# A change to a kernel

A Trainium2 kernel in raw Bass. Each change is traced through the code before it is run; then its result is given, and at the end why.

## The inputs

From the reference program:

~~~python
D_MODEL = 1024
BATCH = 1
SEQ = 1024
DEPTH = 1
MEM_LEN = 256
N_MLSTM_HEADS = 4
MLSTM_HEAD_DIM = 128
MLSTM_WIDTH = N_MLSTM_HEADS * MLSTM_HEAD_DIM
CONV_WIDTH = 4
MLSTM_CHUNK = 128
N_DIFF_HEADS = 4
DIFF_QK_DIM = 64
DIFF_V_DIM = 2 * DIFF_QK_DIM
DIFF_WIDTH = N_DIFF_HEADS * DIFF_V_DIM
Q_BLOCK = 128
N_MEM_HEADS = 4
MEM_HEAD_DIM = 128
MEM_WIDTH = N_MEM_HEADS * MEM_HEAD_DIM
MIX_WIDTH = MLSTM_WIDTH + DIFF_WIDTH + MEM_WIDTH
IN_WIDTHS = (MLSTM_WIDTH, MLSTM_WIDTH, MLSTM_WIDTH,
             2 * N_DIFF_HEADS * DIFF_QK_DIM, 2 * N_DIFF_HEADS * DIFF_QK_DIM, DIFF_WIDTH, DIFF_WIDTH,
             MEM_WIDTH, MEM_WIDTH)
IN_WIDTH = 4608
NORM_EPS = 1e-6
_first_inputs = first_inputs
_narrow_inputs = first_inputs
CHUNK = 64
LEFT_CHUNKS = 8
BAND = (LEFT_CHUNKS + 1) * CHUNK
ATT_HEADS = 8
ATT_HEAD_DIM = 64
ATT_WIDTH = ATT_HEADS * ATT_HEAD_DIM
MAX_REL_DIST = 128
SGU_CHUNK = 128
SGU_GROUPS = 4
SGU_WIDTH = 512
SGU_GROUP_DIM = SGU_WIDTH // SGU_GROUPS
def setup_inputs(seed=0):
    out = dict(first_inputs(seed))
    for name, value in second_inputs(seed + 1).items():
        if name != "x":
            out[name + "_2"] = value
    for name, value in third_inputs(seed + 2).items():
        if name != "x":
            out[name + "_3"] = value
    return out
def setup_inputs(seed=0):
    import zlib
    import numpy as np
    out = dict(_drawn_inputs(seed))
    spreads = {}
    factors = {}
    for name, (base, spread) in spreads.items():
        noise = np.random.default_rng([zlib.crc32(name.encode()), seed]).standard_normal(out[name].shape)
        drawn = base * np.exp(spread * noise) if base else spread * noise
        out[name] = __import__('jax').numpy.asarray(drawn.astype(out[name].dtype))
    for name, factor in factors.items():
        out[name] = (out[name] * factor).astype(out[name].dtype)
    return out
~~~

## The kernel

This version passes the check below. Parts that the changes do not touch are left out, as marked.

~~~python
import math
from contextlib import ExitStack
import concourse.bass as bass
from concourse import mybir
from concourse.alu_op_type import AluOpType as ALU
F32 = mybir.dt.float32
F32R = mybir.dt.float32r
ACT = mybir.ActivationFunctionType
AX = mybir.AxisListType.X
P = 128
D = 1024
KB = D // P
# ... lines 13 to 17 left out
TILES = 16
# ... lines 19 to 29 left out
META = 16
LW = T + META
# ... lines 32 to 45 left out
    def feature(name, w, col, outs, ks=range(KB)):
        add(name, [(w, k, col + o) for o in range(outs) for k in ks], outs // 2)
    def token(name, w, col, outs, quads=2):
# ... lines 49 to 89 left out
    at = 0
# ... lines 91 to 101 left out
class Line:
    def __init__(self, eng, sem):
        self.eng, self.sem, self.n = eng, sem, 0
# ... lines 105 to 108 left out
    def wait(self, n=None):
        self.eng.wait_ge(self.sem, self.n if n is None else n)
def wait(eng, sem, n):
    if isinstance(n, int) and n <= 0:
        return
    eng.wait_ge(sem, n)
def up(base, loop):
    return base if loop is None else loop[0] * loop[1] + base
BLOCKS = (1,2,3,)
def build(nc, xT, memT, stream, params, wqkv, sgu, bias2, lru_w, metaT, outT, o_scr, h_scr, blocks=(1, 2, 3)):
    TL, WH = plan(blocks)
    NSLOT = len(TL) // TILES
    with ExitStack() as ctx:
        sems = {}
        LATER = {"cc_first": ("c_scores", 8), "cc_hi": ("c_exp", 8), "cc_inv_kept": ("c_nm", 8), "cc_lo": ("c_p", 8),
                 "cc_moved": ("c_pt", 8), "cc_rdiag": ("c_ptk", 8), "cc_root": ("c_o", 8), "cc_rroot": ("c_oc", 8),
                 "cc_diag": ("ht_ready", 8), "cc_spread": ("pre_done", 8), "cc_var": ("hn_done", 8), "h3_done": ("d_ot", 8),
                 "h3_loaded0": ("x_again0", 16), "h3_loaded1": ("x_again1", 16), "l_diag": ("d_od", 8),
# ... lines 127 to 133 stand in the diff
            if n > 0:
                eng.wait_ge(*L(name, n))
        def S(name):
            if name in LATER:
                name = LATER[name][0]
            if name not in sems:
                sems[name] = ctx.enter_context(nc.semaphore(name))
            return sems[name]
        base = -(-nc.sbuf_base // 32) * 32
        def at(name, offset, shape, dt=F32):
            return nc.alloc_sbuf_tensor_at(name, shape, dt, offset=base + offset)
        ps = ctx.enter_context(nc.psum_tensor("ps", [P, 8 * BANK], F32))
        RAW = at("raw", 0, [P, 2, TILES, P])
        WHI = at("whi", 16384, [P, 2, TILES, P], F32R)
        WLO = at("wlo", 32768, [P, 2, TILES, P], F32R)
        X = 49152
        XHI = at("xhi", X, [P, KB, T], F32R)
        XLO = at("xlo", X + 32768, [P, KB, T], F32R)
        C = X + 66560
        PAR = at("par", C, [P, NPARAM])
        A = C + 8512
# ... lines 155 to 162 left out
        NCOL = small("norm_columns", [P, KB])
# ... lines 164 to 166 left out
        def half(quad, ob):
            c = QUAD * (quad % 2) + 2 * BANK * ob
            return ps[:, c:c + 2 * BANK]
        def free(quad):
            return S(f"quad_free{quad % 2}")
        def freed(quad, ob, loop=None):
# ... lines 173 to 185 stand in the diff
            return N
        def of(N, step, n):
            return S("norm_" + step), N["before"][step] + n
        def norm_square(act, N, b):
            if b >= 2:
                act.wait_ge(*of(N, "add", b - 1))
            dst = N["acc"][:, :] if b == 0 else N["sq"][:, b % 2, :]
            nc.scalar.activation(dst, N["src"](b), ACT.Square).then_inc(S("norm_sq"), 1)
        def norm_add(dve, N, b):
            if b == 0:
                return
            dve.wait_ge(*of(N, "sq", b + 1))
            if b >= 2:
                dve.wait_ge(*of(N, "add", b - 1))
            nc.vector.tensor_tensor(N["acc"][:, :], N["acc"][:, :], N["sq"][:, b % 2, :], ALU.add)\
                .then_inc(S("norm_add"), 1)
# ... lines 202 to 212 stand in the diff
                mm = nc.tensor.matmul(ps[:, N["bank"] + c:N["bank"] + c + w], ONES[0:rows, :], N["diag"][0:rows, c:c + w],
                                      start=True, stop=True)
            mm.then_inc(S("norm_inv"), 1)
        def norm_root(act, N):
            act.wait_ge(*of(N, "sum", 1))
# ... lines 218 to 224 stand in the diff
            dve.wait_ge(*of(N, "recip", 1))
            nc.vector.tensor_tensor(N["diag"][0:rows, :].rearrange("p (j t) -> p j t", j=tiles),
# ... lines 227 to 232 stand in the diff
            inv = norm_inv(dve, N)
            for b in range(N["nb"] + 1):
                if b < N["nb"]:
                    dst = N["out"](b) if N["out"] else N["sq"][:, b % 2, :]
                    if not N["out"] and b >= 2:
                        dve.wait_ge(*of(N, "lo", b - 1))
                    nc.vector.scalar_tensor_tensor(dst, N["src"](b), N["gain"](b), inv, ALU.mult, ALU.mult)\
                        .then_inc(S("norm_x"), 1)
                if following and b >= 1:
                    norm_add(dve, following, b - 1)
                if b >= 1 and not N["out"]:
# ... lines 244 to 249 stand in the diff
                nc.scalar.activation(N["hi"](b), N["sq"][:, b % 2, :], ACT.Copy).then_inc(S("norm_hi"), 1)
        def slot_start(pe, slot, loop):
            pe.wait_ge(split_done, up(slot + 1, loop))
        def quad_start(pe, quad, loop=None):
            n = 2 * (quad // 2)
# ... lines 255 to 261 stand in the diff
                q = quad + o // o_per_quad
                if o % o_per_quad == 0:
                    quad_start(pe, q, qloop)
                c0 = QUAD * (q % 2) + 2 * BANK * (o % o_per_quad)
                for n, k in enumerate(ks):
                    if before and (o, n) in before:
                        before[o, n]()
                    s, r = slot + t // TILES, (slot + t // TILES) % 2
                    first = t % TILES == 0
                    if first:
# ... lines 272 to 277 stand in the diff
                            mm = nc.tensor.matmul(ps[:, c0 + c:c0 + c + width], w, x(k, a, width),
                                                  start=(n == 0 and m == 0), stop=(n == len(ks) - 1 and m == 2))
# ... lines 280 to 285 stand in the diff
        def down_tiles(pe, where, n, ready, sloop, qloop):
            slot, quad = where
            order = [(o, k) for o in range(4) for k in range(n - 1)] + [(o, n - 1) for o in range(4)]
            order += [(o, k) for o in range(4, 8) for k in range(n)]
            for o, k in order:
                q = quad + o // 2
                if k == 0 and o % 2 == 0:
                    quad_start(pe, q, qloop)
# ... lines 294 to 296 left out
                first = t % TILES == 0
                if first:
                    slot_start(pe, s, sloop)
                if o == 0:
                    pe.wait_ge(*ready(k))
                w_hi, w_lo = WHI[:, r, t % TILES, :], WLO[:, r, t % TILES, :]
                for m, (w, x) in enumerate(((w_hi, hhi), (w_hi, hlo), (w_lo, hhi))):
                    for a, c in ((0, 0), (HALF, BANK)):
# ... lines 305 to 308 left out
                        first = False
                if k == n - 1 and o % 2 == 1:
                    mm.then_inc(quad_ready, 1)
        def token_tiles(pe, where, xhi, xlo, nt=NT):
            slot, quad = where
            for i in range(2):
# ... lines 315 to 317 left out
                first = s > 0
                for tt in range(nt):
# ... lines 320 to 323 left out
                    for kk in range(4):
# ... lines 325 to 327 left out
                        for m, (x, w) in enumerate(((xhi, w_hi), (xhi, w_lo), (xlo, w_hi))):
# ... lines 329 to 332 left out
                            first = False
                    if i == 1 and (tt % 4 == 3 or tt == nt - 1):
                        mm.then_inc(quad_ready, 1)
        xhi = lambda k, a, w: XHI[:, k, a:a + w]
        xlo = lambda k, a, w: XLO[:, k, a:a + w]
# ... lines 338 to 376 left out
        if 1 in blocks:
            XS = at("x_in", A, [P, KB, T])
            NRM1 = norm_set("n1", lambda b: XS[:, b, :], T, lambda b: par("norm_g", b), A + 32768, WH["x_m"][1],
                            hi=lambda b: XHI[:, b, :], lo=lambda b: XLO[:, b, :])
            PR = at("pre", A, [P, 12, T])
            XCV = PR[:, 0:4, :]
            QT = at("q_t", A + 16384, [P, H1, T])
            KT = at("k_t", A + 32768, [P, H1, T])
# ... lines 385 to 408 left out
            GD = small("g_d", [P, 4])
# ... lines 410 to 424 left out
            MXH = at("mem_hi", A + 57344, [P, KB, MEM], F32R)
            MXL = at("mem_lo", A + 65536, [P, KB, MEM], F32R)
            MS = at("mem_in", A + 73728, [P, KB, MEM])
            NRMM = norm_set("nm", lambda b: MS[:, b, :], MEM, lambda b: par("mem_norm_g", b), A + 81920, WH["mem_k"][1],
                            hi=lambda b: MXH[:, b, :], lo=lambda b: MXL[:, b, :])
# ... lines 430 to 456 left out
        def pe_block1(pe):
# ... lines 458 to 464 left out
            for n in range(13):
# ... lines 466 to 476 left out
                if n >= 1:
                    m = n - 1
                    src = KT[:, m % 2, :] if m < 4 else (QT if m < 8 else KT)[:, m % 4, :]
# ... lines 480 to 544 left out
            last = WH["v_d"][1] + 1
# ... lines 546 to 595 left out
            last = WH["q_c"][1] + 1
# ... lines 597 to 626 left out
        def act_block1(act):
# ... lines 628 to 735 left out
            for g in range(2 * H1):
                act.wait_ge(S("d_ot"), g + 1)
                c = BANK * (6 + g % 2)
                nc.scalar.activation(PR[:, 4 + g // 2, HALF * (g % 2):HALF * (g % 2 + 1)], ps[:, c:c + BANK], ACT.Copy,
                                     scale=GD[:, g // 2:g // 2 + 1]).then_inc(S("d_od"), 1)
# ... lines 741 to 792 left out
        def dve_block1(dve):
# ... lines 794 to 978 left out
            for zb in range(13):
                if zb < 12:
                    q = q0 + zb // 2
                    dve.wait_ge(free(q), freed(q, zb % 2))
# ... lines 983 to 988 left out
            for zb in range(8, 12):
                dve.wait_ge(S("y_hi"), zb + 1)
                nc_v.tensor_tensor(YL[:, zb, :], PR[:, zb, :], YHC[:, zb - 8, :].bitcast(F32), ALU.subtract)\
                    .then_inc(S("y_lo"), 1)
            for b in range(KB):
                q = WH["out_1"][1] + b // 2
                dve.wait_ge(quad_ready, q + 1)
                dve.wait_ge(S(f"x_again{b // 2}"), 16)
                nc_v.tensor_tensor(HX[:, b, :], HX[:, b, :], half(q, b % 2), ALU.add).then_inc(free(q), 1)
                if b >= 1:
                    norm_add(dve, NRMF, b - 1)
            norm_add(dve, NRMF, KB - 1)
            norm_apply(dve, NRMF, NRM2 if 2 in blocks else None)
        HH = at("hidden_hi", A + 49152, [P, 4, T], F32R)
        HL = at("hidden_lo", A + 65536, [P, 4, T], F32R)
        FA = at("ff_act", A + 32768, [P, 2, T])
# ... lines 1005 to 1046 stand in the diff
            for b in range(KB):
                q = down_quad + b // 2
                dve.wait_ge(quad_ready, up(q + 1, ql))
                nc.vector.tensor_tensor(stream_tile[:, b, :], stream_tile[:, b, :], half(q, b % 2), ALU.add).then_inc(free(q), 1)
                if N and b >= 1:
                    norm_add(dve, N, b - 1)
            if N:
                norm_add(dve, N, KB - 1)
        def layer(k):
# ... lines 1056 to 1080 stand in the diff
        if 2 in blocks:
            NRM2 = norm_set("n2", lambda b: H[:, b, :], T, lambda b: par("norm_mix_2", b), A + 32768, WH["q_2"][1],
                            hi=lambda b: XHI[:, b, :], lo=lambda b: XLO[:, b, :])
# ... lines 1084 to 1102 left out
            SL = at("sgu_lo", A + 32768, [P, 4, T], F32R)
            TMG = at("merge_tmp", A + 81920, [P, T])
            ST2 = small("stats_2", [P, NT, 6])
# ... lines 1106 to 1112 stand in the diff
            shi, slo = (lambda k, a, w: SH[:, k, a:a + w]), (lambda k, a, w: SL[:, k, a:a + w])
            STEPS2 = [(j, h) for j in range(NT) for h in range(HEADS2)]
            FULL2 = FF2 // 4
# ... lines 1116 to 1118 left out
        def pe_block2(pe):
            norm_sum(pe, NRM2)
            feature_tiles(pe, WH["q_2"], 4, range(KB), xhi, xlo, ready=lambda n: of(NRM2, "lo", n + 1))
            feature_tiles(pe, WH["k_2"], 4, range(KB), xhi, xlo)
            token_tiles(pe, WH["v_2"], xhi, xlo)
            last = WH["v_2"][1] + 1
            quad_start(pe, last + 1)
# ... lines 1126 to 1167 left out
            for pair in range(2):
                feature_tiles(pe, WH[f"gate_0{pair}"], 4, range(KB), xhi, xlo)
                feature_tiles(pe, WH[f"branch_0{pair}"], 4, range(4), ahi, alo,
                              ready=(lambda n: (S("att_lo"), n + 1)) if pair == 0 else None)
            token_tiles(pe, WH["vs_2"], xhi, xlo)
            feature_tiles(pe, WH["u_2"], 4, range(KB), xhi, xlo)
            last = WH["u_2"][1] + 1
            quad_start(pe, last + 1)
            quad_start(pe, last + 2)
# ... lines 1177 to 1183 left out
            pe.wait_ge(S("sgu_v"), 8)
            for pair in range(2):
# ... lines 1186 to 1195 stand in the diff
                for b in range(KB):
                    act.dma_start(H[:, b, :], xT[P * b:P * (b + 1), :]).then_inc(S("h_in"), 16)
                act.wait_ge(S("h_in"), 16 * KB)
                act.wait_ge(S("par_loaded"), 16)
            for b in range(KB):
                if 1 in blocks:
                    act.wait_ge(*of(NRMF, "x", b + 1))
# ... lines 1203 to 1206 left out
            norm_hi(act, NRM2)
            act.wait_ge(S("bias_loaded"), 16)
            nc.scalar.activation(BIAS[:, :, :], BIAS[:, :, :], ACT.Copy, scale=-1.0).then_inc(S("bias_turned"), 1)
            act.wait_ge(S("h_spilled"), 16)
            for name, dst, scale in (("q_2", Q2, -(64.0 ** -0.5)), ("k_2", K2, 1.0)):
                q0 = WH[name][1]
                for b in range(4):
                    q = q0 + b // 2
                    act.wait_ge(quad_ready, q + 1)
                    nc.scalar.activation(dst[:, b, :], half(q, b % 2), ACT.Copy, scale=scale).then_inc(free(q), 1)
            q0 = WH["v_2"][1]
            for s in range(2):
                act.wait_ge(quad_ready, q0 + s + 1)
                for ob in range(2):
                    nc.scalar.activation(V2[:, 4 * s + 2 * ob:4 * s + 2 * ob + 2, :],
                                         half(q0 + s, ob).rearrange("p (t c) -> p t c", t=2), ACT.Copy).then_inc(free(q0 + s), 1)
            n_steps = len(STEPS2)
            for i in range(n_steps + 2):
                if i >= 2:
# ... lines 1226 to 1229 left out
                    nc.scalar.activation(PT2[:, s % 3, 0:n], ps[:, 4 * BANK:4 * BANK + n], ACT.Copy).then_inc(S("a_ptk"), 1)
# ... lines 1231 to 1239 left out
            def gates(branch, pair):
                q0 = WH[f"gate_{branch}{pair}"][1]
                for b in range(4):
                    q = q0 + b // 2
                    act.wait_ge(quad_ready, q + 1)
                    if pair:
                        before = WH[f"branch_{branch}0"][1] + b // 2
                        act.wait_ge(free(before), freed(before, b % 2))
# ... lines 1248 to 1253 left out
            for q in range(WH["branch_01"][1], WH["branch_01"][1] + 2):
                act.wait_ge(free(q), freed(q, 1))
            act.dma_start(SGW[:, :], sgu[:, 0:1024]).then_inc(S("sgu_loaded"), 16)
            act.dma_start(SGN[:, :], sgu[:, 1024:2048]).then_inc(S("sgu_loaded"), 16)
            for s in range(2):
                act.wait_ge(quad_ready, q0 + s + 1)
# ... lines 1260 to 1266 left out
            for b in range(4):
                q = q0 + b // 2
                act.wait_ge(quad_ready, q + 1)
                nc.scalar.activation(U2[:, b, :], half(q, b % 2), ACT.Gelu_apprx_tanh).then_inc(free(q), 1)
            for g in range(4):
# ... lines 1272 to 1274 left out
                nc.scalar.activation(SH[:, g, :], U2[:, g, :], ACT.Copy).then_inc(S("sgu_hi_done"), 1)
            gates(1, 0)
            gates(1, 1)
            for q in range(WH["branch_11"][1], WH["branch_11"][1] + 2):
                act.wait_ge(free(q), freed(q, 1))
            act.dma_start(H2[:, :, :], h_scr.rearrange("(b p) t -> p b t", p=P)).then_inc(S("h2_loaded"), 16)
            for b in range(KB):
                act.wait_ge(S("merged"), b + 1)
                nc.scalar.activation(XHI[:, b, :], MG[:, b, :], ACT.Copy).then_inc(S("mg_hi"), 1)
            for b in range(KB):
# ... lines 1285 to 1294 stand in the diff
                act.wait_ge(free(q), freed(q, b % 2))
                norm_square(act, NRMO, b)
            norm_root(act, NRMO)
        def dve_block2(dve):
            v = Line(dve, S("dve_line2"))
            dve.wait_ge(S("par_loaded"), 16)
            if 1 not in blocks:
                for b in range(KB):
                    norm_add(dve, NRM2, b)
            norm_apply(dve, NRM2)
# ... lines 1305 to 1359 left out
            for tt in range(NT):
                x = VS[:, tt, :]
                nc.vector.tensor_scalar(x, x, MV2[:, tt, 0:1], MV2[:, tt, 1:2], ALU.subtract, ALU.mult).then_inc(S("vn"), 1)
# ... lines 1363 to 1367 left out
            for g in range(4):
                dve.wait_ge(S("mixed"), g + 1)
                dve.wait_ge(free(uq + g // 2), freed(uq + g // 2, g % 2))
# ... lines 1371 to 1377 left out
            for g in range(4):
                dve.wait_ge(S("sgu_hi_done"), g + 1)
                nc.vector.tensor_tensor(SL[:, g, :], U2[:, g, :], SH[:, g, :].bitcast(F32), ALU.subtract)\
# ... lines 1381 to 1383 left out
            for b in range(KB):
                dve.wait_ge(S("mg_hi"), b + 1)
                nc.vector.tensor_tensor(XLO[:, b, :], MG[:, b, :], XHI[:, b, :].bitcast(F32), ALU.subtract).then_inc(S("mg_lo"), 1)
            dve.wait_ge(S("h2_loaded"), 16)
            for b in range(KB):
# ... lines 1389 to 1400 stand in the diff
            MT = at("meta", A + 49152, [P, KB, META])
            XH3 = at("xhi3", X, [P, KB, LW], F32R)
            XL3 = at("xlo3", X + 33280, [P, KB, LW], F32R)
            FIRST3 = WH[PAIRS3[0][0]][1]
            NRM3M = norm_set("n3m", lambda b: MT[:, b, :], META, lambda b: par("norm_mix_g_3", b), A + 49664, FIRST3,
                             hi=lambda b: XH3[:, b, 0:META], lo=lambda b: XL3[:, b, 0:META])
            NRM3 = norm_set("n3", lambda b: H2I[:, b, :], T, lambda b: par("norm_mix_g_3", b), A + 32768, FIRST3,
                            hi=lambda b: XH3[:, b, META:LW], lo=lambda b: XL3[:, b, META:LW])
# ... lines 1409 to 1429 left out
            THIRDS = ((0, 348), (348, 346), (694, 346))
            LCOL = small("lru_columns", [P, NT])
            MCOL = small("cc_mean_columns", [P, NT])
            VCOL = small("cc_var_columns", [P, NT])
# ... lines 1434 to 1440 stand in the diff
                     for name, _ in PAIRS3 for n in range(2)]
            QUAD3 = {("l" if k == "g" and i >= 12 else k, b): FIRST3 + i for i, (k, b) in enumerate(TRIOS)}
            MINE, OTHER = QUAD * (WH["out_3b"][1] % 2), QUAD * ((WH["out_3b"][1] + 1) % 2)
# ... lines 1444 to 1450 left out
        def pe_out(pe, name, o, ready=None):
# ... lines 1452 to 1459 left out
            for k in range(KB):
                if ready:
                    pe.wait_ge(*ready(k))
# ... lines 1463 to 1469 left out
            mm.then_inc(quad_ready, 1)
# ... lines 1471 to 1478 left out
        def pe_block3(pe):
# ... lines 1480 to 1503 left out
            last = QUAD3["l", 3]
# ... lines 1505 to 1536 left out
            def lru_half(o, between=None):
                c0 = MINE + 2 * BANK * (o % 2)
                wait_later(pe, "lh_kept", o - 1)
                for k in range(4):
# ... lines 1541 to 1544 left out
                    first = t % TILES == 0
# ... lines 1546 to 1550 left out
                    for m, (w, x) in enumerate(((w_hi, xhi), (w_hi, xlo), (w_lo, xhi))):
                        for a in (0, HALF):
# ... lines 1553 to 1556 left out
                            first = False
# ... lines 1558 to 1562 left out
            def cc_columns():
                pe.wait_ge(*L("cc_rows", 2))
                columns(32, OTHER)
                columns(0, OTHER + BANK).then_inc(S("cc_cols"), 1)
# ... lines 1567 to 1582 left out
            def rms_columns():
                pe.wait_ge(*L("cc_rroot", 1))
                columns(0, OTHER + 2 * BANK).then_inc(S("r_cols"), 1)
# ... lines 1586 to 1595 stand in the diff
                for b in range(KB):
                    act.dma_start(H2I[:, b, :], xT[P * b:P * (b + 1), :]).then_inc(S("h2_in"), 16)
                act.wait_ge(S("h2_in"), 16 * KB)
                act.wait_ge(S("par_loaded"), 16)
            else:
                act.wait_ge(*of(NRMO, "sum", 1))
# ... lines 1602 to 1607 left out
            norm_hi(act, NRM3M)
            for b in range(KB):
                if 2 in blocks:
                    act.wait_ge(*of(NRMO, "x", b + 1))
# ... lines 1612 to 1617 left out
            nc.scalar.activation(NCT[:, :], NCT[:, :], ACT.Exp, scale=-1.0).then_inc(S("rate_a"), 1)
# ... lines 1619 to 1621 left out
            def keep(kind, b, dst, pad, func):
                q = QUAD3[kind, b]
                act.wait_ge(quad_ready, q + 1)
                c, w, rest = 3 * BANK * (q % 2), THIRDS[0][1], THIRDS[1][1]
# ... lines 1626 to 1641 left out
            def long_first(b):
                act.wait_ge(S("c_gated"), b + 1)
                nc.scalar.activation(CCO[:, b, :], CC[:, b, META:META + T], ACT.Identity, bias=par("cc_conv_b_3", b),
                                     scale=par("cc_conv_w_3", b)).then_inc(S("cc_first"), 1)
            def short_first(b):
# ... lines 1647 to 1649 left out
                nc.scalar.activation(TX[:, :], XL_[:, b, 0:LW], ACT.Identity, bias=par("lru_conv_b_3", b),
                                     scale=par("lru_conv_w_3", b)).then_inc(S("l_first"), 1)
# ... lines 1652 to 1721 left out
            for b in range(4):
                act.wait_ge(*L("l_scaled", b + 1))
                nc.scalar.activation(XHI[:, b, :], YLW[:, b, META:LW], ACT.Copy).then_inc(S("l_hi"), 1)
            act.wait_ge(*L("l_lo", 4))
            act.dma_start(HL3[1][:, :, :], h_blocks[:, 4:8, :]).then_inc(S("h3_loaded1"), 16)
            def keep_half(o):
                act.wait_ge(*L("lh_ready", o + 1))
                c0 = MINE + 2 * BANK * (o % 2)
                nc.scalar.activation(HL3[o // 4][:, o % 4, :], ps[:, c0:c0 + T], ACT.Copy).then_inc(S("lh_kept"), 1)
# ... lines 1731 to 1736 left out
            for row in (32, 0):
                nc.scalar.activation(ROWS3[row:row + 1, :], ps[row:row + 1, OTHER + 2 * BANK:OTHER + 2 * BANK + T], ACT.Copy)\
                    .then_inc(S("cc_rows"), 1)
# ... lines 1740 to 1743 left out
            for b in range(4):
                act.wait_ge(*L("cc_moved", 2 * (b + 1)))
                nc.scalar.activation(CCO[:, b, :], CCO[:, b, :], ACT.Silu, bias=par("cc_ln_b_3", b),
                                     scale=par("cc_ln_g_3", b)).then_inc(S("cc_silu"), 1)
                act.wait_ge(S("cc_silu"), b + 1)
                nc.scalar.activation(XHI[:, 4 + b, :], CCO[:, b, :], ACT.Copy, scale=par("out_norm_cc_g_3", b))\
# ... lines 1750 to 1753 left out
                square(8 + b, CCO[:, b, :])
            act.wait_ge(*L("m_sum", 12))
            nc.scalar.activation(ROWS3[0:1, :], ps[0:1, OTHER:OTHER + T], ACT.Sqrt, bias=EPSC[0:1, :], scale=1.0 / (4 * P))\
                .then_inc(S("cc_rroot"), 1)
            act.wait_ge(S("cc_inv"), 1)
            nc.scalar.activation(INVC[:, :], ps[:, OTHER + 2 * BANK:OTHER + 2 * BANK + T], ACT.Copy).then_inc(S("cc_inv_kept"), 1)
# ... lines 1760 to 1769 stand in the diff
                act.wait_ge(free(q), freed(q, b % 2))
                norm_square(act, NRME, b)
            norm_root(act, NRME)
        def dve_block3(dve):
            v = Line(dve, S("dve_line3"))
            dve.wait_ge(S("par_loaded"), 16)
            for b in range(KB):
                norm_add(dve, NRM3M, b)
            norm_apply(dve, NRM3M)
            for b in range(KB):
                norm_add(dve, NRM3, b)
            norm_apply(dve, NRM3)
            dve.wait_ge(S("h2_spilled"), 16)
            dve.wait_ge(*of(NRM3, "lo", KB))
# ... lines 1784 to 1794 left out
            def kept(kind, b):
# ... lines 1796 to 1901 left out
            nc.vector.scalar_tensor_tensor(VCOL[:, :], s2, 1.0 / (4 * P), VCOL[:, :], ALU.mult, ALU.subtract).then_inc(S("cc_var"), 1)
# ... lines 1903 to 1912 left out
            def cc_low(b):
                dve.wait_ge(*L("cc_hi", b + 1))
                nc.vector.scalar_tensor_tensor(XLO[:, 4 + b, :], CCO[:, b, :], par("out_norm_cc_g_3", b),
                                               XHI[:, 4 + b, :].bitcast(F32), ALU.mult, ALU.subtract).then_inc(S("cc_lo"), 1)
# ... lines 1917 to 1924 left out
            dve.wait_ge(*L("r_cols", 1))
# ... lines 1926 to 1929 left out
            dve.wait_ge(*L("cc_lo", 4))
            for b in range(KB):
                q = WH["out_3b"][1] + b // 2
                dve.wait_ge(quad_ready, q + 1)
# ... lines 1934 to 1945 stand in the diff
            if 1 in blocks:
                pe_block1(pe)
# ... lines 1948 to 1960 left out
        def _(act):
# ... lines 1962 to 1968 left out
            for b in range(KB):
                act.wait_ge(*of(NRME, "x", b + 1))
                act.dma_start(outT[P * b:P * (b + 1), :], H3[:, b, :]).then_inc(S("stored"), 16)
# ... lines 1972 to 1984 left out
        at, n = PARAMS[name]
# ... lines 1986 to 2030 left out
~~~

## The check

Each version is built for the chip and then run in the instruction-level simulator with its race detector on. The run must end, and the outputs must be finite and agree with the reference within bounds. A version can fail by a data race, a semaphore race, a deadlock, NaN or inf, wrong values, a read of memory that it has not written, or a refusal by the build. The simulator fills memory that was never written with NaN and refuses most reads of bytes that still belong to an earlier tile. The race detector takes semaphore waits and drains, with what follows from them, as order. Queue order serves between TensorE's matmuls and transposes, except in the row-tile case below; on another engine it does not order a compute instruction's write after an earlier compute instruction's read, whatever the distance. It also counts as data races, when nothing orders them, two engines on one PSUM bank and 32-partition quadrant, reads included; two matmuls from different row tiles of one tiling mode into one bank and quadrant; and two Pool instructions in which different Q7 cores both read or both write the same 16 partitions, the cores being counted from each operand's start partition. A wait on an engine's compute instruction covers its earlier compute instructions. Most reads of SBUF or PSUM bytes last written under another tensor's name are refused, padding included.

## Change 1, to the kernel above

~~~diff
--- before.py
+++ after.py
@@ -127,7 +127,7 @@
                  "l_first": ("conv_done", 16), "l_hi": ("silu_done", 4), "l_inv": ("skip_done", 4), "l_lo": ("qkv_ready", 12),
                  "l_root": ("c_done", 8), "l_scaled": ("e_done", 8), "lh_kept": ("num_ready", 8), "lh_ready": ("cu_ready", 8),
                  "m_sq": ("bc_ready", 8), "m_sum": ("kt_ready", 8), "pads_set": ("sc_ready", 8), "l_cols": ("vt_ready", 8),
-                 "cc_rows": ("vt_kept", 8), "cc_cols": ("w_exp", 8), "r_cols": ("pt_done", 8)}
+                 "ff_raw": ("d_sq", 32), "cc_used": ("d_o", 32), "mg_used": ("d_norm", 4), "ff_x": ("d_on", 32), "cc_rows": ("vt_kept", 8), "cc_cols": ("w_exp", 8), "r_cols": ("pt_done", 8)}
         def L(name, n):
             return S(name), LATER[name][1] + n
         def wait_later(eng, name, n):
@@ -173,13 +173,17 @@
             return up(2 * (quad // 2) + ob + 1, loop)
         quad_ready, split_done, slot_used, hi_done = S("quad_ready"), S("split_done"), S("slot_used"), S("hi_done")
         raw_loaded = [S("raw_loaded0"), S("raw_loaded1")]
-        norm_counts = dict(sq=0, add=0, sum=0, root=0, recip=0, diag=0, inv=0, x=0, hi=0, lo=0)
-        def norm_set(name, src, n, gain, scr, before, nb=KB, hi=None, lo=None, out=None, bank=0):
+        norm_counts = dict(sq=0, add=0, sum=0, root=0, recip=0, diag=0, inv=0, x=0, hi=0, lo=0, used=0, kept=0)
+        def norm_set(name, src, n, gain, scr, before, nb=KB, hi=None, lo=None, out=None, bank=0, spread_at=None):
             N = dict(bank=QUAD * ((before + 1) % 2) + BANK * bank, src=src, n=n, gain=gain, nb=nb, hi=hi, lo=lo, out=out, before=dict(norm_counts),
                      sq=at(f"{name}_sq", scr, [P, 2, n]), acc=at(f"{name}_acc", scr + 8 * n, [P, n]),
                      diag=at(f"{name}_diag", scr + 12 * n, [P, n]))
             applied = nb if gain else 0
-            cut = nb if hi else 0
+            cut = (2 * nb if spread_at else nb) if hi else 0
+            if spread_at:
+                N["kept"] = at(f"{name}_spread", spread_at, [P, n])
+                norm_counts["used"] += nb - 1
+                norm_counts["kept"] += 1
             for step, k in (("sq", nb), ("add", nb - 1), ("sum", 1), ("root", 1), ("recip", 1), ("diag", 1),
                             ("inv", 1), ("x", applied), ("hi", cut), ("lo", cut)):
                 norm_counts[step] += k
@@ -202,11 +206,15 @@
         def norm_tiles(N):
             return [(j, min(P, N["n"] - P * j)) for j in range(-(-N["n"] // P))]
         def norm_sum(pe, N):
+            norm_columns(pe, N)
+            norm_spread(pe, N)
+        def norm_columns(pe, N):
             pe.wait_ge(*of(N, "add", N["nb"] - 1))
             for j, w in norm_tiles(N):
                 mm = nc.tensor.matmul(ps[0:w, N["bank"] + j:N["bank"] + j + 1], N["acc"][:, P * j:P * j + w],
                                       par("ones", 0, 1), start=True, stop=True)
             mm.then_inc(S("norm_sum"), 1)
+        def norm_spread(pe, N):
             pe.wait_ge(*of(N, "diag", 1))
             for c in range(0, N["n"], HALF):
                 w, rows = min(HALF, N["n"] - c), min(P, N["n"])
@@ -218,7 +226,16 @@
             tiles, rows = len(norm_tiles(N)), min(P, N["n"])
             nc.scalar.activation(NCOL[0:rows, 0:tiles], ps[0:rows, N["bank"]:N["bank"] + tiles], ACT.Sqrt, bias=EPSC[0:rows, :],
                                  scale=1.0 / (N["nb"] * P)).then_inc(S("norm_root"), 1)
-        def norm_inv(dve, N):
+        def raw_high(act, N, b):
+            nc.scalar.activation(N["hi"](b), N["src"](b), ACT.Copy, scale=N["gain"](b)).then_inc(S("norm_hi"), 1)
+        def raw_low(dve, N, b):
+            dve.wait_ge(*of(N, "hi", b + 1))
+            nc.vector.scalar_tensor_tensor(N["lo"](b), N["src"](b), N["gain"](b), N["hi"](b).bitcast(F32),
+                                           ALU.mult, ALU.subtract).then_inc(S("norm_lo"), 1)
+        def norm_keep(act, N):
+            act.wait_ge(*of(N, "inv", 1))
+            nc.scalar.activation(N["kept"][:, :], ps[:, N["bank"]:N["bank"] + N["n"]], ACT.Copy).then_inc(S("norm_kept"), 1)
+        def norm_diag(dve, N):
             tiles, rows = len(norm_tiles(N)), min(P, N["n"])
             dve.wait_ge(*of(N, "root", 1))
             nc.vector.reciprocal(NCOL[0:rows, 0:tiles], NCOL[0:rows, 0:tiles]).then_inc(S("norm_recip"), 1)
@@ -227,6 +244,8 @@
                                     IDENT[0:rows, 0:rows].unsqueeze(1).to_broadcast([rows, tiles, rows]),
                                     NCOL[0:rows, 0:tiles].unsqueeze(2).to_broadcast([rows, tiles, rows]), ALU.mult)\
                 .then_inc(S("norm_diag"), 1)
+        def norm_inv(dve, N):
+            norm_diag(dve, N)
             dve.wait_ge(*of(N, "inv", 1))
             return ps[:, N["bank"]:N["bank"] + N["n"]]
         def norm_apply(dve, N, following=None):
@@ -244,6 +263,26 @@
                     dve.wait_ge(*of(N, "hi", b))
                     nc.vector.tensor_tensor(N["lo"](b - 1), N["sq"][:, (b - 1) % 2, :], N["hi"](b - 1).bitcast(F32),
                                             ALU.subtract).then_inc(S("norm_lo"), 1)
+        def norm_again(dve, N, first, end):
+            for b in range(first, end):
+                if b >= 2:
+                    dve.wait_ge(*of(N, "lo", KB + b - 1))
+                nc.vector.scalar_tensor_tensor(N["sq"][:, b % 2, :], N["src"](b), N["gain"](b), N["kept"][:, :],
+                                               ALU.mult, ALU.mult).then_inc(S("norm_x"), 1)
+                if b >= 1:
+                    norm_low_again(dve, N, b - 1)
+        def norm_low_again(dve, N, b):
+            dve.wait_ge(*of(N, "hi", KB + b + 1))
+            nc.vector.tensor_tensor(N["lo"](b), N["sq"][:, b % 2, :], N["hi"](b).bitcast(F32), ALU.subtract)\
+                .then_inc(S("norm_lo"), 1)
+        def norm_hi_again(act, N, last_raw):
+            for b in range(KB):
+                act.wait_ge(*of(N, "x", b + 1))
+                if b < KB - 1:
+                    act.wait_ge(*of(N, "used", b + 1))
+                else:
+                    act.wait_ge(quad_ready, last_raw + 1)
+                nc.scalar.activation(N["hi"](b), N["sq"][:, b % 2, :], ACT.Copy).then_inc(S("norm_hi"), 1)
         def norm_hi(act, N):
             for b in range(N["nb"]):
                 act.wait_ge(*of(N, "x", b + 1))
@@ -255,7 +294,9 @@
             if loop is not None or n > 0:
                 pe.wait_ge(free(quad), up(n, loop))
         def feature_tiles(pe, where, outs, ks, xhi, xlo, chunks=((0, HALF, 0), (HALF, HALF, BANK)), ready=None,
-                          qloop=None, sloop=None, o_per_quad=2, before=None):
+                          qloop=None, sloop=None, o_per_quad=2, before=None, raw=None, last=None):
+            if raw:
+                ready = lambda n: of(raw[0], "lo", n + 1)
             slot, quad = where
             t = 0
             for o in range(outs):
@@ -272,6 +313,8 @@
                         slot_start(pe, s, sloop)
                     if ready and o == 0:
                         pe.wait_ge(*ready(n))
+                    if raw and o == raw[1]:
+                        pe.wait_ge(*of(raw[0], "lo", KB + n + 1))
                     w_hi, w_lo = WHI[:, r, t % TILES, :], WLO[:, r, t % TILES, :]
                     for m, (w, x) in enumerate(((w_hi, xhi), (w_hi, xlo), (w_lo, xhi))):
                         for a, width, c in chunks:
@@ -280,6 +323,10 @@
                             if first and (s > 0 or sloop is not None):
                                 mm.then_inc(slot_used, 1)
                             first = False
+                    if raw and o == raw[1] - 1 and n < KB - 1:
+                        mm.then_inc(S("norm_used"), 1)
+                    if last and o == outs - 1 and n < len(ks) - 1:
+                        mm.then_inc(last, 1)
                     t += 1
                 if o % o_per_quad == o_per_quad - 1:
                     mm.then_inc(quad_ready, 1)
@@ -1005,42 +1052,61 @@
         FT = at("ff_tmp", A + 40960, [P, 2, T])
         hhi = lambda k, a, w: HH[:, k, a:a + w]
         hlo = lambda k, a, w: HL[:, k, a:a + w]
-        def pe_group(pe, k, n, up_where, down_where, blocks_before, loop, ready):
+        RAW_OUTS = 2
+        def pe_group(pe, k, n, up_where, down_where, blocks_before, loop, N=None):
             sl = loop and (loop[0], loop[1])
             ql = loop and (loop[0], loop[2])
             outs = 2 * n if k == "f2" else n
-            feature_tiles(pe, up_where, outs, range(KB), xhi, xlo, ready=ready, sloop=sl, qloop=ql,
-                          o_per_quad=outs // n)
+            before = N and {(0, 5 if k == "f2" else 6): lambda: norm_columns(pe, N), (1, 2): lambda: norm_spread(pe, N)}
+            feature_tiles(pe, up_where, outs, range(KB), xhi, xlo, sloop=sl, qloop=ql, o_per_quad=outs // n,
+                          before=before, raw=N and (N, RAW_OUTS))
             bl = loop and (loop[0], n)
             down_tiles(pe, down_where, n, lambda m: (S(k + "_lo"), up(blocks_before + m + 1, bl)), sl, ql)
-        def made(eng, k, j, up_quad, blocks_before, loop):
-            if k == "f2":
+        def made(eng, k, j, up_quad, blocks_before, loop, N):
+            if k == "f2" and N and j == 0:
+                eng.wait_ge(*L("ff_x", 1))
+            elif k == "f2":
                 eng.wait_ge(free(up_quad + j), freed(up_quad + j, 1, loop and (loop[0], loop[2])))
             else:
                 eng.wait_ge(S("f3_x"), up(blocks_before + j + 1, loop and (loop[0], 4)))
-        def act_group(act, k, n, up_quad, blocks_before, loop):
+        def act_group(act, k, n, up_quad, blocks_before, loop, N=None):
             ql, bl = loop and (loop[0], loop[2]), loop and (loop[0], n)
             for j in range(n):
                 q = up_quad + j
-                act.wait_ge(quad_ready, up(q + 1, ql))
-                nc.scalar.activation(FA[:, j % 2, :], half(q, 0), ACT.Silu if k == "f2" else ACT.Relu)\
-                    .then_inc(free(q), 1 if k == "f2" else 2)
-                made(act, k, j, up_quad, blocks_before, loop)
+                if N and k == "f2" and j == 0:
+                    act.wait_ge(free(q), freed(q, 0))
+                    nc.scalar.activation(FA[:, 0, :], FA[:, 0, :], ACT.Silu).then_inc(S("ff_raw"), 1)
+                elif not N or j >= RAW_OUTS:
+                    act.wait_ge(quad_ready, up(q + 1, ql))
+                    nc.scalar.activation(FA[:, j % 2, :], half(q, 0), ACT.Silu if k == "f2" else ACT.Relu)\
+                        .then_inc(free(q), 1 if k == "f2" else 2)
+                made(act, k, j, up_quad, blocks_before, loop, N)
                 nc.scalar.activation(HH[:, j, :], FT[:, j % 2, :], ACT.Copy).then_inc(S(k + "_hi"), 1)
-        def dve_group(dve, k, n, up_quad, down_quad, blocks_before, loop, stream_tile, N=None):
+        def relu_raw(dve, N, j, q):
+            dve.wait_ge(quad_ready, q + 1)
+            nc.vector.scalar_tensor_tensor(FA[:, j % 2, :], half(q, 0), 0.0, N["kept"][:, :], ALU.max, ALU.mult)\
+                .then_inc(free(q), 2)
+        def dve_group(dve, k, n, up_quad, down_quad, blocks_before, loop, stream_tile, N=None, first=None):
             ql, bl = loop and (loop[0], loop[2]), loop and (loop[0], n)
             for j in range(n):
                 q = up_quad + j
                 if j >= 2:
                     dve.wait_ge(S(k + "_lo"), up(blocks_before + j - 1, bl))
-                if k == "f2":
+                if k == "f2" and first and j == 0:
+                    dve.wait_ge(quad_ready, q + 1)
+                    nc.vector.tensor_tensor(FA[:, 0, :], half(q, 0), first["kept"][:, :], ALU.mult).then_inc(free(q), 1)
+                    nc.vector.tensor_tensor(FT[:, 0, :], half(q, 1), first["kept"][:, :], ALU.mult).then_inc(free(q), 1)
+                    dve.wait_ge(*L("ff_raw", 1))
+                    dve.wait_ge(free(q), freed(q, 1))
+                    nc.vector.tensor_tensor(FT[:, 0, :], FA[:, 0, :], FT[:, 0, :], ALU.mult).then_inc(S("ff_x"), 1)
+                elif k == "f2":
                     dve.wait_ge(free(q), freed(q, 0, ql))
                     nc.vector.tensor_tensor(FT[:, j % 2, :], FA[:, j % 2, :], half(q, 1), ALU.mult).then_inc(free(q), 1)
                 else:
                     dve.wait_ge(free(q), freed(q, 1, ql))
                     nc.vector.tensor_tensor(FT[:, j % 2, :], FA[:, j % 2, :], FA[:, j % 2, :], ALU.mult)\
                         .then_inc(S(k + "_x"), 1)
-                made(dve, k, j, up_quad, blocks_before, loop)
+                made(dve, k, j, up_quad, blocks_before, loop, first)
                 dve.wait_ge(S(k + "_hi"), up(blocks_before + j + 1, bl))
                 nc.vector.tensor_tensor(HL[:, j, :], FT[:, j % 2, :], HH[:, j, :].bitcast(F32), ALU.subtract)\
                     .then_inc(S(k + "_lo"), 1)
@@ -1056,25 +1122,25 @@
             b, ff = (2, FF2) if k == "f2" else (3, FF3)
             slots, quads = (6, 8) if k == "f2" else (4, 8)
             return lambda g: (WH[f"up_{b}_{g}"], WH[f"down_{b}_{g}"]), ff // 4, ff % 4, slots, quads
-        def pe_groups(pe, k, ready):
+        def pe_groups(pe, k, N):
             at_group, full, rest, slots, quads = layer(k)
-            pe_group(pe, k, 4, *at_group(0), 0, None, ready)
+            pe_group(pe, k, 4, *at_group(0), 0, None, N)
             with pe.Fori(1, full) as i:
-                pe_group(pe, k, 4, *at_group(0), 0, (i, slots, quads), None)
+                pe_group(pe, k, 4, *at_group(0), 0, (i, slots, quads))
             if rest:
-                pe_group(pe, k, rest, *at_group(full), 4 * full, None, None)
-        def act_groups(act, k):
+                pe_group(pe, k, rest, *at_group(full), 4 * full, None)
+        def act_groups(act, k, N):
             at_group, full, rest, slots, quads = layer(k)
-            act_group(act, k, 4, at_group(0)[0][1], 0, None)
+            act_group(act, k, 4, at_group(0)[0][1], 0, None, N)
             with act.Fori(1, full) as i:
                 act_group(act, k, 4, at_group(0)[0][1], 0, (i, slots, quads))
             if rest:
                 act_group(act, k, rest, at_group(full)[0][1], 4 * full, None)
-        def dve_groups(dve, k, stream_tile, N):
+        def dve_groups(dve, k, stream_tile, first, N):
             at_group, full, rest, slots, quads = layer(k)
             up_q, down_q = at_group(0)[0][1], at_group(0)[1][1]
             last = full if rest else full - 1
-            dve_group(dve, k, 4, up_q, down_q, 0, None, stream_tile)
+            dve_group(dve, k, 4, up_q, down_q, 0, None, stream_tile, first=first)
             with dve.Fori(1, last) as i:
                 dve_group(dve, k, 4, up_q, down_q, 0, (i, slots, quads), stream_tile)
             dve_group(dve, k, rest or 4, at_group(last)[0][1], at_group(last)[1][1], 4 * last, None, stream_tile, N)
@@ -1106,7 +1172,7 @@
             MV2 = small("mean_var_2", [P, NT, 2])
             H2 = at("h2", A, [P, KB, T])
             NRMG = norm_set("n2g", lambda b: H2[:, b, :], T, lambda b: par("norm_ffn_2", b), A + 32768, WH["up_2_0"][1],
-                            hi=lambda b: XHI[:, b, :], lo=lambda b: XLO[:, b, :])
+                            hi=lambda b: XHI[:, b, :], lo=lambda b: XLO[:, b, :], spread_at=A + 81920)
             NRMO = norm_set("n2o", lambda b: H2[:, b, :], T, lambda b: par("norm_final_2", b), A + 32768, 0,
                             out=lambda b: H2[:, b, :])
             ahi, alo = (lambda k, a, w: ATH[:, k, a:a + w]), (lambda k, a, w: ATL[:, k, a:a + w])
@@ -1186,10 +1252,8 @@
                 feature_tiles(pe, WH[f"gate_1{pair}"], 4, range(KB), xhi, xlo)
                 feature_tiles(pe, WH[f"branch_1{pair}"], 4, range(4), shi, slo,
                               ready=(lambda n: (S("sgu_lo_done"), n + 1)) if pair == 0 else None)
-            feature_tiles(pe, WH["out_2"], 8, range(KB), xhi, xlo, ready=lambda n: (S("mg_lo"), n + 1))
-            norm_sum(pe, NRMG)
-            ready = lambda n: of(NRMG, "lo", n + 1)
-            pe_groups(pe, "f2", ready)
+            feature_tiles(pe, WH["out_2"], 8, range(KB), xhi, xlo, ready=lambda n: (S("mg_lo"), n + 1), last=S("mg_used"))
+            pe_groups(pe, "f2", NRMG)
             norm_sum(pe, NRMO)
         def act_block2(act):
             if 1 not in blocks:
@@ -1285,10 +1349,14 @@
                 q = WH["out_2"][1] + b // 2
                 act.wait_ge(free(q), freed(q, b % 2))
                 norm_square(act, NRMG, b)
+                if b < KB - 1:
+                    act.wait_ge(*L("mg_used", b + 1))
+                raw_high(act, NRMG, b)
             norm_root(act, NRMG)
-            norm_hi(act, NRMG)
-            act.wait_ge(*of(NRMG, "lo", KB))
-            act_groups(act, "f2")
+            norm_keep(act, NRMG)
+            norm_hi_again(act, NRMG, WH["up_2_0"][1])
+            act.wait_ge(*of(NRMG, "lo", 2 * KB))
+            act_groups(act, "f2", NRMG)
             q0 = WH[f"down_2_{(FF2 - 1) // 4}"][1]
             for b in range(KB):
                 q = q0 + b // 2
@@ -1389,12 +1457,21 @@
                 q = WH["out_2"][1] + b // 2
                 dve.wait_ge(quad_ready, q + 1)
                 nc.vector.tensor_tensor(H2[:, b, :], H2[:, b, :], half(q, b % 2), ALU.add).then_inc(free(q), 1)
-                if b >= 1:
+                if 1 <= b < KB - 1:
                     norm_add(dve, NRMG, b - 1)
+                if b == 5:
+                    for i in range(6):
+                        raw_low(dve, NRMG, i)
+            norm_add(dve, NRMG, KB - 2)
+            raw_low(dve, NRMG, KB - 2)
             norm_add(dve, NRMG, KB - 1)
-            norm_apply(dve, NRMG)
-            dve.wait_ge(*of(NRMG, "lo", KB))
-            dve_groups(dve, "f2", H2, NRMO)
+            raw_low(dve, NRMG, KB - 1)
+            norm_diag(dve, NRMG)
+            dve.wait_ge(*of(NRMG, "kept", 1))
+            norm_again(dve, NRMG, 0, KB)
+            norm_low_again(dve, NRMG, KB - 1)
+            dve.wait_ge(*of(NRMG, "lo", 2 * KB))
+            dve_groups(dve, "f2", H2, NRMG, NRMO)
             norm_apply(dve, NRMO)
         if 3 in blocks:
             H2I = H2 if 2 in blocks else at("h2", A, [P, KB, T])
@@ -1434,7 +1511,7 @@
             RCOL = small("cc_root_columns", [P, NT])
             H3 = at("h3", A, [P, KB, T])
             NRMP = norm_set("n3p", lambda b: H3[:, b, :], T, lambda b: par("norm_mlp_g_3", b), A + 54336, WH["up_3_0"][1],
-                            hi=lambda b: XHI[:, b, :], lo=lambda b: XLO[:, b, :])
+                            hi=lambda b: XHI[:, b, :], lo=lambda b: XLO[:, b, :], bank=2, spread_at=A + 81920)
             NRME = norm_set("n3o", lambda b: H3[:, b, :], T, lambda b: par("norm_final_g_3", b), A + 32768, 0,
                             out=lambda b: H3[:, b, :])
             TRIOS = [(name[0] if name[0] != "v" else "vg"[n], int(name[-1]) + (n if name[0] != "v" else 0))
@@ -1586,10 +1663,9 @@
             def rms_spread():
                 pe.wait_ge(*L("cc_rdiag", 1))
                 spread(DIAG3, OTHER + 2 * BANK).then_inc(S("cc_inv"), 1)
-            feature_tiles(pe, WH["out_3b"], 8, range(4, 8), xhi, xlo, ready=lambda n: L("cc_lo", n + 1),
+            feature_tiles(pe, WH["out_3b"], 8, range(4, 8), xhi, xlo, ready=lambda n: L("cc_lo", n + 1), last=S("cc_used"),
                           before={(1, 0): rms_sums, (1, 2): rms_columns, (2, 0): rms_spread, (3, 0): lambda: pe.wait_ge(*L("cc_inv_kept", 1))})
-            norm_sum(pe, NRMP)
-            pe_groups(pe, "f3", lambda n: of(NRMP, "lo", n + 1))
+            pe_groups(pe, "f3", NRMP)
             norm_sum(pe, NRME)
         def act_block3(act):
             if 2 not in blocks:
@@ -1760,10 +1836,14 @@
             for b in range(KB):
                 act.wait_ge(*L("h3_done", b + 1))
                 norm_square(act, NRMP, b)
+                if b >= 4 and b < KB - 1:
+                    act.wait_ge(*L("cc_used", b - 3))
+                raw_high(act, NRMP, b)
             norm_root(act, NRMP)
-            norm_hi(act, NRMP)
-            act.wait_ge(*of(NRMP, "lo", KB))
-            act_groups(act, "f3")
+            norm_keep(act, NRMP)
+            norm_hi_again(act, NRMP, WH["up_3_0"][1] + RAW_OUTS - 1)
+            act.wait_ge(*of(NRMP, "lo", 2 * KB))
+            act_groups(act, "f3", NRMP)
             q0 = WH[f"down_3_{FF3 // 4 - 1}"][1]
             for b in range(KB):
                 q = q0 + b // 2
@@ -1934,12 +2014,27 @@
                 nc.vector.tensor_tensor(H3[:, b, :], half(q, b % 2), INVC[:, :], ALU.mult).then_inc(free(q), 1)
                 dve.wait_ge(free(q), freed(q, b % 2))
                 nc.vector.tensor_tensor(H3[:, b, :], H3[:, b, :], HL3[b // 4][:, b % 4, :], ALU.add).then_inc(S("h3_done"), 1)
-                if b >= 1:
+                if 1 <= b < KB - 1:
                     norm_add(dve, NRMP, b - 1)
+                if 1 <= b < 5:
+                    raw_low(dve, NRMP, b - 1)
+                if b == 5:
+                    raw_low(dve, NRMP, 4)
+                    raw_low(dve, NRMP, 5)
+            norm_add(dve, NRMP, KB - 2)
             norm_add(dve, NRMP, KB - 1)
-            norm_apply(dve, NRMP)
-            dve.wait_ge(*of(NRMP, "lo", KB))
-            dve_groups(dve, "f3", H3, NRME)
+            raw_low(dve, NRMP, KB - 2)
+            raw_low(dve, NRMP, KB - 1)
+            norm_diag(dve, NRMP)
+            dve.wait_ge(*of(NRMP, "kept", 1))
+            up_q = WH["up_3_0"][1]
+            relu_raw(dve, NRMP, 0, up_q)
+            norm_again(dve, NRMP, 0, 5)
+            relu_raw(dve, NRMP, 1, up_q + 1)
+            norm_again(dve, NRMP, 5, KB)
+            norm_low_again(dve, NRMP, KB - 1)
+            dve.wait_ge(*of(NRMP, "lo", 2 * KB))
+            dve_groups(dve, "f3", H3, NRMP, NRME)
             norm_apply(dve, NRME)
         @block.tensor
         def _(pe):
~~~

### Trace

1. The diff in order.
- `LATER`: adds `ff_raw` (d_sq, 32), `cc_used` (d_o, 32), `mg_used` (d_norm, 4), `ff_x` (d_on, 32).
- `norm_set`: `spread_at` adds a [P, n] tile `kept`, doubles the `hi` and `lo` counts, adds `used` and `kept` counts.
- `norm_sum` splits into `norm_columns` and `norm_spread`; `norm_inv` is split, with `norm_diag` as its first part.
- New helpers: `raw_high`, `raw_low`, `norm_keep`, `norm_again`, `norm_low_again`, `norm_hi_again`, touching XHI, XLO, `sq`, `kept`.
- `feature_tiles`: `raw` and `last` add waits and increments of `norm_used` and of `last`.
- `RAW_OUTS = 2`; `pe_group`, `made`, `act_group`, `dve_group`, `relu_raw` treat the first group of f2 and f3 specially (FA, FT, quad_free).
- NRMG and NRMP get `spread_at=A + 81920`; NRMP gets `bank=2`.
- Blocks 2 and 3 on PE, ACT and DVE call the new helpers.

2. Raw writes over the out_2 operand. Does `raw_high` overwrite XHI[b] while PE still reads it for out_2? PE increments `mg_used` at o = 7 after k = n, for n = 0 to 6. ACT for b = 0 waits for count 1, for b = 6 count 7, and for b = 7 the wait `free(q), freed(q, 1)` on the last out_2 quad stands in front. That quad is freed by DVE after `quad_ready`, so PE is done. `raw_low` waits on `hi` b+1, which follows the same waits, so XLO[b] is covered too. The counts follow `L`: offset 4 plus b+1; the d_norm increments lie in left-out lines, so the offset itself is not checkable. The ordering closes on the printed waits.

3. DVE side of the same stretch. At b = 5 six `raw_low` calls run, i = 0 to 5, waiting for `hi` 1 to 6. ACT's `norm_square` for b = 5 waits only for the DVE free of block 5, already issued, and for `norm_add` b-1 = 4, issued before at trip b = 5 (which issues `norm_add` 4). No cycle: squares up to 5 need adds through 4. Then trips 6 and 7 add: b = 6 gives `norm_add` 5, then after the loop 6 and 7. Seven additions result, as `add` nb-1 expects.

4. PE in f2's first group. `outs` is 8, n is 4, so `o_per_quad=outs // n` is 2. With `raw=(NRMG, 2)`, o = 0 and o = 1 use raw operands and wait for `lo` 1 to 8. From o = 2 the operand is the normalised one, with `lo` 9 to 16. `norm_columns` runs before (0, 5), `norm_spread` before (1, 2). Thus raw output fills exactly one quad, j = 0; quads j = 1, 2, 3 hold normalised results.

5. Does quad j = 1 overwrite the norm bank before `norm_keep` reads it? NRMG's bank is in the parity opposite to up_2_0's first quad, which is j = 1's. Its first matmul at o = 2, n = 0 waits `of(raw[0], "lo", KB + n + 1)`. That `lo` comes after `norm_again`, which DVE runs only past `kept`. So ACT's read of the bank precedes. The rewriting of XHI waits `used` b+1 for b below 7 and `quad_ready` up_q+1 for b = 7, so PE's raw reads at o = 1 are finished. Both hold.

6. f2, j = 0. DVE waits `quad_ready` q+1, writes FA[:, 0] and FT[:, 0] and adds 2 to free(q). ACT waits `freed(q, 0)`, applies Silu in place, increments `ff_raw`. DVE waits `ff_raw` 1 and `freed(q, 1)`, multiplies into FT[:, 0], increments `ff_x`. Both engines pass `made` through `L("ff_x", 1)`. ACT writes HH[:, 0], DVE HL[:, 0]. FA lies on NRMG's `sq` at A + 32768, but both engines passed `lo` 2·KB first. Sound.

7. f2, j = 1. Who applies Silu to half(q, 0) of the second quad? On ACT the branches are `if N and k == "f2" and j == 0:`, false for j = 1, and `elif not N or j >= RAW_OUTS:`. The call `act_groups(act, "f2", NRMG)` passes N on to `act_group(act, k, 4, at_group(0)[0][1], 0, None, N)`, so `not N` is False; `1 >= 2` is False. Neither branch runs. ACT issues no activation on this quad and no `then_inc(free(q), 1)`.

8. DVE at j = 1: `first and j == 0` is false, so it takes `elif k == "f2":` with `dve.wait_ge(free(q), freed(q, 0, ql))`. Let q = up_q + 1. Before this quad the counter of its parity stands at 2·(q // 2): two for every earlier quad of that parity. The wait asks 2·(q // 2) + 1. The missing increment is the one from step 7. The only other increment for this quad is DVE's own, behind this wait.

9. Can anyone else supply it? ACT goes on to `made`, which for j = 1 waits `free(up_quad + j), freed(up_quad + j, 1, ...)` = 2·(q // 2) + 2, and blocks on DVE. PE fills j = 2 (the other parity, already freed by two in step 6), then `quad_start` for j = 3 needs free of j = 1's parity at 2·(q // 2) + 2 and blocks. PE increments `quad_ready`, never `quad_free`. A later use of that parity is behind `quad_start`. All three engines stand, on every schedule.

10. Is it specific to f2? For f3, `outs` is 4 and `o_per_quad` is 1, so RAW_OUTS = 2 outputs fill two quads. `relu_raw` runs for up_q and up_q + 1 with `then_inc(free(q), 2)`, and the ACT skip for j below 2 matches it. Only for f2 do two outputs share one quad while the skip still counts quads. The f3 path would not be reached anyway.

11. Remaining f3 points, briefly. NRMP with `bank=2` uses banks 2 and 3 of the opposite parity while the o = 1 quad uses banks 0 and 1, so `norm_spread` before (1, 2) does not touch its accumulation: the Trainium skill's PSUM page confines a first matmul's clearing to the bank containing its output. The kept tile starts at A + 81920, where hidden_lo (A + 65536 plus 16384 bytes) ends, so those two do not overlap.

12. Weighing: the printed lines before the first f2 group show no unordered access; the reused semaphore offsets rest on left-out lines. The missing Silu and missing quad_free increment for j = 1 are certain whatever the schedule. The forecast is that DVE, ACT and PE wait on each other in the first feed-forward group of block 2 and the run never ends.

Verdict before the run: it deadlocks (chance of passing: 3 in 100).

### Result

The version deadlocked.

~~~text
DeadlockException: Deadlock detected!
simulate(): machine quiescent with 11 timeline(s) still parked — deadlock:
  Core 0: PE waits for ACT, ACT waits for PE.
  The program has branches, so an instruction said to be still to come may never run.
  Core 0: PE is stuck at I-7492 (EventSemaphore, just before kernel.py:321): quad_free0 (Sem112) is 53 and must be >= 54. ACT I-16009 (Activation, kernel.py:1081) would add 1, but comes 47 instructions after I-15935, where ACT is stuck; 57 more instructions would add to it.
  Core 0: ACT is stuck at I-15935 (Activation, kernel.py:230): d_norm (Sem143) is 4 and must be >= 5. PE I-7546 (Matmult, kernel.py:321) would add 1, but comes 54 instructions after I-7492, where PE is stuck; 6 more instructions would add to it.
  Core 0: DVE is stuck at I-13676 (TensorTensor, kernel.py:204): norm_sq (Sem182) is 33 and must be >= 34. ACT I-15937 (Activation, kernel.py:197) would add 1, but comes 1 instruction after I-15935, where ACT is stuck; 46 more instru
~~~

## Trying a fix

ACT stands before `raw_high(act, NRMG, 0)`: d_norm is 4 and must be >= 5, the first `mg_used`. PE gives that at o = 7 of out_2, but stands at o = 6: quad_free0 is 53 and must be >= 54, lacking DVE's add for b = 3. DVE is held at b = 2 in `norm_add(dve, NRMG, 1)`: norm_sq is 33 and must be >= 34, the square of b = 1, behind ACT's wait; its line is cut. The change set this off by putting the `mg_used` wait between squares. A repair must issue squares 0 to 5 first, yet `raw_high` 0 to 5 before square 6, since DVE takes `raw_low` 0 to 5 at b = 5. Block 3 waits only from b = 4, so is free of this. Steps 7 to 9 hold too: f2's j = 1 needs its Silu.

~~~diff
--- before.py
+++ after.py
@@ -1077,5 +1077,5 @@
                     act.wait_ge(free(q), freed(q, 0))
                     nc.scalar.activation(FA[:, 0, :], FA[:, 0, :], ACT.Silu).then_inc(S("ff_raw"), 1)
-                elif not N or j >= RAW_OUTS:
+                elif not N or k == "f2" or j >= RAW_OUTS:
                     act.wait_ge(quad_ready, up(q + 1, ql))
                     nc.scalar.activation(FA[:, j % 2, :], half(q, 0), ACT.Silu if k == "f2" else ACT.Relu)\
@@ -1350,7 +1350,9 @@
                 act.wait_ge(free(q), freed(q, b % 2))
                 norm_square(act, NRMG, b)
-                if b < KB - 1:
-                    act.wait_ge(*L("mg_used", b + 1))
-                raw_high(act, NRMG, b)
+                if b >= 5:
+                    for i in range(0 if b == 5 else b, b + 1):
+                        if i < KB - 1:
+                            act.wait_ge(*L("mg_used", i + 1))
+                        raw_high(act, NRMG, i)
             norm_root(act, NRMG)
             norm_keep(act, NRMG)
~~~

Squares 0 to 5 need no `mg_used`, so DVE frees b = 0 to 3 and PE reaches o = 7. `raw_high` keeps its order and its eight counts, and square 6 follows it as DVE's `raw_low` expects. In f2, ACT now adds the first free and the Silu for j = 1 to 3, while f3 still skips two quads. What remains open is block 3: the offsets 32 and the bytes at A + 81920 rest on left-out lines. A pass is likelier than not. Chance of passing: 77 in 100.

The patched version passed the check.

The run confirms both hunks together; neither was run alone, and the version was not run on a chip. The deadlock is cured, not quieted: the `mg_used` waits and all eight `raw_high` calls stay. What is given up is the interleaving of `raw_high` 0 to 4 with squares 1 to 5. The try's sentence that squares 0 to 5 must be issued first is too strict: DVE's free for b = 3 stands behind `norm_add(dve, NRMG, 1)`, which needs only squares 0 and 1. That `raw_high` 0 to 5 must precede square 6 is right. The bytes at A + 81920 and the offsets of 32, which the forecast left open, raised no error; they are not block 3's alone, since `ff_raw`, `ff_x` and NRMG's kept tile belong to block 2. The printed lines show no other place to mend.

## Why change 1 failed

The rule that decides the case comes from the code and the message: a wait holds back everything behind it in its engine's stream, so nothing that the awaited increment itself depends on, directly or through a third engine, may stand behind it. Before the change ACT's loop over `out_2` held squares only, and XHI was rewritten by `norm_hi` after `norm_root`, when all eight blocks had been freed; no wait that depends on PE's last output stood in front of a square that PE needed in order to reach that output.

The second fault, which the first one hid, has its own rule: a skip must count in the unit of the work done elsewhere. `RAW_OUTS` counts outputs, while `j` counts quads. In f2 two outputs share one quad, so only j = 0 is handled elsewhere.

A chip would hang too; the Trainium skill's page on debugging hangs names unsatisfiable semaphore waits as a cause.

The trace in hindsight. The outcome was reached by a wrong cause: steps 7 to 9 decided it.

Step 3 is false: "No cycle: squares up to 5 need adds through 4." On ACT, square 1 stands behind `raw_high` for b = 0, whose `mg_used` comes only at o = 7. Also false there is "Then trips 6 and 7 add": `1 <= b < KB - 1` stops at trip 6.

Step 4 is imprecise: the waits for `lo` 1 to 8 stand at o = 0 only, and o = 1 follows them in PE's stream.

Step 12 is false: "in the first feed-forward group of block 2"; the run stopped in `out_2`.

The fault of steps 7 to 9, no Silu or increment for f2's j = 1, is real by the code, but the failing run stopped before it. The patched version lacks it, through `or k == "f2"`.

Step 2 left the offset of `mg_used` to unprinted lines; the message's 4 and 5 agree with it.

To carry over. When a change puts a wait on a matmul loop's last output into another engine's per-block loop, check whether that engine's later blocks feed, through a third engine, the PSUM release that the matmul loop needs to reach its last output.
